# A change to a kernel

A Trainium2 kernel in raw Bass. Each change is traced through the code before it is run; then its result is given, and at the end why.

## The inputs

From the reference program:

~~~python
D_MODEL = 2048
BATCH = 1
SEQ = 256
DEPTH = 1
MLA_HEADS = 8
MLA_Q_RANK = 768
MLA_KV_RANK = 512
MLA_NOPE = 128
MLA_ROPE = 64
MLA_V = 128
ROPE_THETA = 10000.0
Q_BLOCK = 128
NSA_HEADS = 8
NSA_GROUPS = 2
NSA_HPG = NSA_HEADS // NSA_GROUPS
NSA_DK = 192
NSA_DV = 128
CMP_LEN = 32
CMP_STRIDE = 16
CMP_HIDDEN = 256
SLC_LEN = 64
SLC_TOPN = 16
WINDOW = 512
N_BRANCH = 3
NSA_Q_BLOCK = 64
REL_BUCKETS = 32
REL_MAX_DIST = 128
D_FF = 5632
EPS = 1e-6
MIX_WIDTH = MLA_HEADS * MLA_V + NSA_HEADS * NSA_DV
IN_SPLITS = (
    MLA_Q_RANK,
    MLA_KV_RANK,
    MLA_ROPE,
    NSA_HEADS * NSA_DK,
    N_BRANCH * NSA_GROUPS * NSA_DK,
    N_BRANCH * NSA_GROUPS * NSA_DV,
    NSA_HEADS * N_BRANCH,
)
D_IN = sum(IN_SPLITS)
kernel_name = 'hybrid_mla_nsa_macaron_adaln'
_drawn_inputs = setup_inputs
def setup_inputs(seed: int = 0) -> dict:
    key = jax.random.key(seed)
    keys = iter(jax.random.split(key, 40))
    L, D = DEPTH, D_MODEL
    def nrm(shape, s=1.0):
        return jax.random.normal(next(keys), shape, jnp.float32) * s
    def w(shape, fan_in, s=1.0):
        return nrm(shape, s * fan_in ** -0.5)
    def gain(shape):
        return 1.0 + nrm(shape, 0.02)
    return {
        'x': nrm((BATCH, SEQ, D)),
        'c': nrm((BATCH, D)),
        'w_ada': w((L, D, 9 * D), D, 0.5),
        'b_ada': nrm((L, 9 * D), 0.02),
        'norm_ffn1': gain((L, D)),
        'w1_gate': w((L, D, D_FF), D),
        'w1_up': w((L, D, D_FF), D),
        'w1_down': w((L, D_FF, D), D_FF),
        'norm_mix': gain((L, D)),
        'w_in': w((L, D, D_IN), D),
        'mla_q_norm': gain((L, MLA_Q_RANK)),
        'w_uq': w((L, MLA_Q_RANK, MLA_HEADS * (MLA_NOPE + MLA_ROPE)), MLA_Q_RANK),
        'mla_kv_norm': gain((L, MLA_KV_RANK)),
        'w_ukv': w((L, MLA_KV_RANK, MLA_HEADS * (MLA_NOPE + MLA_V)), MLA_KV_RANK),
        'pe_cmp_k': nrm((L, CMP_LEN, NSA_DK), 0.1),
        'w_cmp_k1': w((L, CMP_LEN * NSA_DK, CMP_HIDDEN), CMP_LEN * NSA_DK),
        'w_cmp_k2': w((L, CMP_HIDDEN, NSA_DK), CMP_HIDDEN),
        'pe_cmp_v': nrm((L, CMP_LEN, NSA_DV), 0.1),
        'w_cmp_v1': w((L, CMP_LEN * NSA_DV, CMP_HIDDEN), CMP_LEN * NSA_DV),
        'w_cmp_v2': w((L, CMP_HIDDEN, NSA_DV), CMP_HIDDEN),
        'rel_bias': nrm((REL_BUCKETS, NSA_HEADS), 0.1),
        'w_out': w((L, MIX_WIDTH, D), MIX_WIDTH),
        'norm_ffn2': gain((L, D)),
        'w2_gate': w((L, D, D_FF), D),
        'w2_up': w((L, D, D_FF), D),
        'w2_down': w((L, D_FF, D), D_FF),
        'norm_final': gain((D,)),
    }
def setup_inputs(seed=0):
    import zlib
    import numpy as np
    out = dict(_drawn_inputs(seed))
    spreads = {}
    factors = {'b_ada': 3.779,
     'norm_ffn1': 8.0,
     'norm_mix': 8.0,
     'mla_q_norm': 8.0,
     'mla_kv_norm': 8.0,
     'pe_cmp_k': 8.0,
     'w_cmp_k1': 3.644,
     'w_cmp_k2': 3.633,
     'pe_cmp_v': 40.092,
     'rel_bias': 24.502,
     'norm_ffn2': 23.001,
     'norm_final': 8.504}
    for name, (base, spread) in spreads.items():
        noise = np.random.default_rng([zlib.crc32(name.encode()), seed]).standard_normal(out[name].shape)
        drawn = base * np.exp(spread * noise) if base else spread * noise
        out[name] = __import__('jax').numpy.asarray(drawn.astype(out[name].dtype))
    for name, factor in factors.items():
        out[name] = (out[name] * factor).astype(out[name].dtype)
    return out
~~~

## The kernel

This version passes the check below. Parts that the changes do not touch are left out, as marked.

~~~python
from contextlib import ExitStack
import numpy as np
import concourse.bass as bass
from concourse import mybir
P = 128
F32 = mybir.dt.float32
F32R = mybir.dt.float32r
ALU = mybir.AluOpType
ACT = mybir.ActivationFunctionType
AX = mybir.AxisListType
D, SEQ, FF = 2048, 256, 5632
TT = SEQ // P
KD = D // P
KF = FF // P
CW = 512
Q_RANK, KV_RANK, ROPE, NOPE, VD = 768, 512, 64, 128, 128
HEADS = 8
DK = NOPE + ROPE
GROUPS, HPG = 2, 4
CMP_LEN, CMP_STRIDE, CMP_HID = 32, 16, 256
N_CMP = (SEQ - CMP_LEN) // CMP_STRIDE + 1
BUCKETS, MAX_DIST = 32, 128
EPS = 1e-6
# ... lines 24 to 26 left out
C_Q, C_KV, C_KR = 0, Q_RANK, Q_RANK + KV_RANK
C_NQ = C_KR + ROPE
C_NK = C_NQ + HEADS * DK
C_NV = C_NK + 3 * GROUPS * DK
C_NG = C_NV + 3 * GROUPS * VD
D_IN = C_NG + HEADS * 3
LAST_W = D_IN - (D_IN // CW) * CW
# ... lines 34 to 38 left out
STAGES = {"gu0": (FF // CW, KD), "dn0": (D // CW, KF // 2), "win": (D_IN // CW + 1, KD // 2),
          "uq": (HEADS * DK // CW, Q_RANK // P // 2), "ukv": (HEADS * 2 * P // CW, KV_RANK // P // 2),
          "wout": (D // CW, KD // 2), "gu1": (FF // CW, KD), "dn1": (D // CW, KF // 2)}
# ... lines 42 to 72 left out
    before, steps, uses, last, step = {}, {}, [0, 0], [None, None], 0
# ... lines 74 to 88 left out
class Unit:
    def __init__(self, stage, first, i=None, step=1, times=1):
        self.stage, self.first, self.i, self.step, self.times = stage, first, i, step, times
    def at(self, f):
        v = [f(self.first + r * self.step) for r in range(self.times)]
        if self.i is None or self.times == 1:
            return v[0]
        by = v[1] - v[0]
        assert all(b - a == by for a, b in zip(v, v[1:])), (self.stage, v)
        return self.i * by + v[0]
    def done(self, j):
        return self.at(lambda u: PANELS[self.stage, u, j][0] + 1)
    def slot(self, j):
        return PANELS[self.stage, self.first, j][3]
    def landed(self, j):
        return self.at(lambda u: 16 * PANELS[self.stage, u, j][1])
    def slot_free(self, j):
        if PANELS[self.stage, self.first, j][2] is None:
            return None
        return self.at(lambda u: PANELS[self.stage, u, j][2] + 1)
# ... lines 109 to 138 left out
def decoder_layer(nc, x, c, w_ada, b_ada, norm_ffn1, w1_gate, w1_up, w1_down, norm_mix, w_in,
# ... lines 140 to 154 left out
    out_t = out[0].rearrange("(t p) n -> p t n", p=P)
    with ExitStack() as ctx:
        def sb(name, shape, dt=F32, within=ctx):
            return within.enter_context(nc.sbuf_tensor(name, shape, dt))
        def sem(name):
            return ctx.enter_context(nc.semaphore(name))
        ident = sb("ident", [P, P])
        ones = sb("ones", [P, P])
        x_sb = sb("x_sb", [P, TT, D])
# ... lines 164 to 168 left out
        VROWS = {"ffn1": 0, "mix": 16, "ffn2": 32, "q": 48, "kv": 54, "c": 58}
# ... lines 170 to 173 left out
        stat = sb("stat", [P, 6, 4])
# ... lines 175 to 189 left out
        with ExitStack() as s:
            gate_b = sb("gate_b", [P, D], within=s)
            final_b = sb("final_b", [P, D], within=s)
# ... lines 193 to 215 left out
        with ExitStack() as s:
            proj = sb("proj", [P, TT, D_IN], within=s)
            q_mla = sb("q_mla", [P, TT, HEADS * DK], within=s)
            kT128 = sb("kT128", [P, 6, SEQ], within=s)
            kT64 = sb("kT64", [ROPE, 6, SEQ], within=s)
# ... lines 221 to 223 left out
            with ExitStack() as s2:
                kpe128 = sb("kpe128", [P, CMP_LEN, GROUPS * N_CMP], within=s2)
                kpe64 = sb("kpe64", [ROPE, CMP_LEN, GROUPS * N_CMP], within=s2)
                vpe = sb("vpe", [P, CMP_LEN, GROUPS * N_CMP], within=s2)
            kv_mla = sb("kv_mla", [P, TT, HEADS * 2 * P], within=s)
            with ExitStack() as s2:
# ... lines 230 to 232 left out
                peT = sb("peT", [P, 3, CMP_LEN], within=s2)
# ... lines 234 to 240 left out
        pe_sb = sb("pe_sb", [CMP_LEN, DK + VD])
        rstd_b = sb("rstd_b", [P, SEQ])
        x_sq = sb("x_sq", [P, TT, D // CW])
        cmp_p = norm_tmp
        o_nsa, o_mla = proj[:, :, 0:HEADS * VD], q_mla[:, :, 0:HEADS * VD]
        cmp_pT = kT128[:, 0:2, :]
        NSA = 2 * HEADS
        ps = ctx.enter_context(nc.psum_tensor("ps", [P, 8, CW], F32))
        T_BANK, ADA_BANK, MISC_BANK = 4, 6, 7
# ... lines 250 to 263 left out
        nrm = {n: {m: sem(f"{m}_{n}") for m in ("squares", "mean", "root", "xn_done", "turned", "tmp_done",
                                               "T_hi_done", "T_lo_done")}
               for n in ("ffn1", "mix", "ffn2", "mla", "o", "final")}
        gat = [{n: sem(f"{n}{f}") for n in ("diag_done", "gate_mm", "gate_b_done")} for f in range(3)]
        res = {n: {m: sem(f"{m}_{n}") for m in ("bank_read", "x_added")} for n in ("dn0", "wout", "dn1")}
        copied = {n: sem(f"copied_{n}") for n in ("win", "uq", "ukv")}
# ... lines 270 to 276 stand in the diff
                                 "cmp_turned", "cmp_copied", "cmp_pv", "cmp_o", "cmp_w_landed",
                                 "rope_landed")}
        final_done, final_b_landed, stored = sem("final_done"), sem("final_b_landed"), sem("stored")
        NORM_OF = {"gu0": "ffn1", "win": "mix", "gu1": "ffn2", "wout": "o"}
# ... lines 281 to 286 stand in the diff
        def shift_col(n, k):
            c = SHIFT_OF[n] * KD + k
            return mod_cols[:, c:c + 1]
        ada_by_pe = sem("ada_by_pe")
        def ada_use(q, p):
            return 2 * q + p // RING + 1 + (CMP_PANELS // RING if q >= LATE else 0)
        tile_done = sem("tile_done")
        TILE_BASE, n_units = {}, 0
        for stage in ("dn0", "win", "wout", "dn1"):
# ... lines 296 to 306 left out
        def _(sp):
            def load(U, j, src, width=CW):
                free = U.slot_free(j)
                if free is not None:
                    sp.wait_ge(lo_done, free)
                dst = raw[:, U.slot(j), :].rearrange("p (k n) -> p k n", k=2)[:, :, 0:width]
                sp.dma_start(dst, src).then_inc(raw_landed[U.slot(j)], 16)
            def columns(w, k, U, width=CW):
                return w[:, k:k + 2, bass.ds(U.at(lambda u: u * CW), width)]
            def load_ada(U, e, p):
                col = U.at(lambda u: ada_column(ADA_OF[U.stage, u][e][0]))
                q0, a = ADA_OF[U.stage, U.first][e]
                if p == 0:
                    if ADA_BEFORE[q0][1] is not None:
                        sp.wait_ge(acc_step, U.at(lambda u: ADA_BEFORE[ADA_OF[U.stage, u][e][0]][2]))
                    else:
                        sp.wait_ge(rows_set, 1)
                    sp.dma_start(b_row[0:1, a, :], b_ada[0:1, bass.ds(col * CW, CW)]).then_inc(b_landed[a], 16)
                if U.stage == "start":
                    r = U.first
                    if p % 2:
                        if U.first > 0 or p >= RING:
                            sp.wait_ge(ada_by_pe, r * 4 + (p - RING + 1) // 2)
                    elif U.first > 0 or p >= RING:
                        sp.wait_ge(acc_step, r * START_STEPS + (p - RING + 2 if p >= RING else p - RING + 1))
                elif q0 == LATE and p < RING:
                    sp.wait_ge(A["cw_used"], CMP_PANELS - RING + p + 1)
                elif U.stage == "gu0":
                    sp.wait_ge(acc_step, ada_steps(U, e, max(0, 2 * (p - RING + 1))))
                else:
                    sp.wait_ge(acc_step, ada_steps(U, e, 2 * (p - RING + 1)))
# ... lines 338 to 372 left out
            sp.wait_ge(copied["win"], 1)
            sp.dma_start(w2k[:, :, :], tiles(w_cmp_k2[0])).then_inc(A["cmp_w_landed"], 16)
            sp.dma_start(w2v[:, :, :], tiles(w_cmp_v2[0])).then_inc(A["cmp_w_landed"], 16)
# ... lines 376 to 381 left out
            for m in range(CMP_PANELS):
                l0 = m % 8 * 4
                if m < RING:
                    sp.wait_ge(acc_step, ADA_STEPS[LATE])
                else:
                    sp.wait_ge(A["cw_used"], m - RING + 1)
                rows, src = [(P, k1[0:P]), (ROPE, k1[P:DK]), (P, v1)][m // 8]
                sp.dma_start(ada_raw[0:rows, m % RING, :].rearrange("p (l n) -> p l n", l=4),
                             src[:, l0:l0 + 4, :]).then_inc(ada_landed[m % RING], 16)
                if m == RING:
                    sp.wait_ge(mm_done, Unit("win", STAGES["win"][0] - 1).done(KD // 2 - 1))
                    sp.dma_start(rope_sb[:, :, :, :], rope_c).then_inc(A["rope_landed"], 16)
                    sp.wait_ge(rev_stored, 16)
                    sp.dma_start(bias[:, :, :], bass.AP(tensor=bias_scratch, offset=P - 1,
                                                        ap=[[383, P], [P * 384, HEADS + 1], [1, SEQ]]))\
                        .then_inc(A["bias_landed"], 16)
            for i, (U, j, w) in enumerate(small[RING:]):
# ... lines 399 to 409 left out
            for U in units(sp, "wout", 1, STAGES["wout"][0]):
                load_unit(U, out_rows)
            load_unit(Unit("gu1", 0), gate_up(1))
            for a, b in ((1, 5), (5, STAGES["gu1"][0])):
                for U in units(sp, "gu1", a, b):
                    load_unit(U, gate_up(1))
            load_unit(Unit("dn1", 0), rows_of(down_w[1]))
            sp.wait_ge(gat[2]["gate_b_done"], 4)
            sp.dma_start(final_b[:, :], norm_final.rearrange("(a n) -> a n", a=1).broadcast_to([P, D]))\
# ... lines 419 to 430 stand in the diff
            pool.memset(ones[:, :], 1.0).then_inc(ones_set, 1)
            n_step = 0
            def rotate(t1, t2, cos, sin, tmp):
                nonlocal n_step
                for o, a, b in ((0, t1, cos), (1, t2, sin), (2, t1, sin), (3, t2, cos)):
                    pool.tensor_tensor(tmp[o], a, b, ALU.mult).then_inc(pool_step, 1)
# ... lines 437 to 442 left out
            def round_lo(n, r, T, k):
                pool.wait_ge(nrm[n]["T_hi_done"], r + 1)
                pool.tensor_tensor(T[1][:, k:k + 2, :].rearrange("p k n -> p (k n)"), norm_tmp[:, r % 2, :],
                                   T[0][:, k:k + 2, :].rearrange("p k n -> p (k n)").bitcast(F32), ALU.subtract)\
                    .then_inc(nrm[n]["T_lo_done"], 1)
            for r in range(KD // 2):
                round_lo("ffn1", r, (hT_hi, hT_lo), 2 * r)
            for r in range(5):
                round_lo("mla", r, cqT if r < 3 else ckvT, 2 * r if r < 3 else 2 * r - 6)
            half, hh = ROPE // 2, HEADS // 2
            pool.wait_ge(A["rope_landed"], 16)
            pool.wait_ge(mod_done, LATE)
            for t in range(TT):
                kr = proj[:, t, C_KR:C_KR + ROPE]
                rotate(kr[:, 0:half], kr[:, half:ROPE], rope_sb[:, t, 0, :], rope_sb[:, t, 1, :],
                       [rope_tmp[:, o, 0:half] for o in range(4)])
            pool.wait_ge(copied["uq"], 2 * STAGES["uq"][0])
# ... lines 460 to 466 left out
        def _(pe):
# ... lines 468 to 471 left out
            def panel(U, j, T, k, bank, first, last, width=CW, tile_ready=None):
# ... lines 473 to 475 left out
                for t in range(TT):
                    if tile_ready is not None:
                        tile_ready(t)
                    for kk in range(2):
                        mm = three(ps[:, bank + t, 0:width], T[0][:, k + kk, t * P:(t + 1) * P],
# ... lines 481 to 483 left out
                    if t == 0 and signal_tile:
                        mm.then_inc(tile_done, 1)
                mm.then_inc(mm_done, 1)
            def turn_ada(U, e):
                q = U.at(lambda u: ADA_OF[U.stage, u][e][0])
                a = ADA_OF[U.stage, U.first][e][1]
                pe.wait_ge(acc_step, ada_steps(U, e, START_STEPS if U.stage == "start" else KD))
                if not (U.stage == "start" and U.first == 0):
                    pe.wait_ge(mod_done, q)
                for b in range(4):
                    mm = pe.transpose(ps[:, ADA_BANK, b * P:(b + 1) * P], acc[:, a, b * P:(b + 1) * P], ident[:, :])
                mm.then_inc(acc_turned, 1)
            def start_ada(q, after):
                for p in (1, 3, 5, 7):
                    pe.wait_ge(ada_landed[p % RING], q * 32 + 16 * (p // RING + 1))
                    for kk in range(2):
                        k = 2 * p + kk
                        mm = pe.matmul(ps[0:1, ROW_BANK[q % 2], :], silu_c[:, k:k + 1],
# ... lines 502 to 505 left out
            def turn_norm(n, r, src):
# ... lines 507 to 513 left out
                for kk in range(2):
                    for t in range(TT):
                        dst = ps[:, T_BANK + r % nb, (kk * TT + t) * P:(kk * TT + t + 1) * P]
                        mm = pe.transpose(dst, src(2 * r + kk, t), ident[:, :])
# ... lines 518 to 520 left out
            def spread_rstd(n, bank):
                pe.wait_ge(nrm[n]["xn_done"], 1)
                for t in range(TT):
                    mm = pe.matmul(ps[:, bank, t * P:(t + 1) * P], ones[:, :], diag_r[:, t, :], start=True, stop=True)
# ... lines 525 to 580 left out
            pe.transpose(ps[:, MISC_BANK, 0:NV], v_rows[:, :], ident[0:NV, 0:NV]).then_inc(v_turned, 1)
# ... lines 582 to 584 left out
            def first_panel(j):
                if j % 2 == 0:
                    pe.wait_ge(nrm["ffn1"]["T_lo_done"], j // 2 + 1)
# ... lines 588 to 609 left out
            def first_rounds(n, src, added=None):
                for r in range(NBANKS[n]):
                    if added is not None:
                        pe.wait_ge(added, 2 * (r // 2) + 2)
                    turn_norm(n, r, src)
                    if r == 0 and n in RSTD_USE:
                        spread_rstd(n, MISC_BANK)
# ... lines 617 to 619 left out
            for U in units(pe, "dn0", 1, D // CW):
                down_unit(0, U)
            def project_in(U, width=CW):
                L = STAGES["win"][1]
                for j in range(L):
                    def tile_ready(t):
                        if j == 0 and U.first > 0:
                            pe.wait_ge(copied["win"], U.at(lambda u: 2 * (u - 1) + t + 1))
                        elif j == 0:
                            pe.wait_ge(res["dn0"]["bank_read"], 2 * (D // CW))
                    if U.first == 0:
                        rounds_ahead("mix", j)
                        pe.wait_ge(nrm["mix"]["T_lo_done"], j + 1)
                    panel(U, j, (hT_hi, hT_lo), 2 * j, 0, j == 0, j == L - 1, width, tile_ready)
                    if j == 0 and U.first > 0 and U.first % 2 == 0:
                        turn_ada(before(U), 0)
            pe.wait_ge(mod_done, ADA_OF["win", 1][0][0])
            first_rounds("mix", x_tile, res["dn0"]["x_added"])
# ... lines 638 to 661 stand in the diff
                                      proj[:, t, C_NV + g * VD:C_NV + (g + 1) * VD], ident[:, :])
            mm.then_inc(A["v_turned_c"], 1)
            pe.wait_ge(mod_done, LATE)
            for m in range(CMP_PANELS):
                which, l0 = m // 8, m % 8 * 4
                if m % 8 == 0:
                    pe.wait_ge(A["kpe_done"], (4, 8, 12)[which])
                pe.wait_ge(ada_landed[m % RING], 16 * (2 * LATE + m // RING + 1))
                blocks, rows = ((kpe128, P), (kpe64, ROPE), (vpe, P))[which]
                for l in range(4):
                    mm = pe.matmul(ps[0:GROUPS * N_CMP, 6 + which // 2, 0:CMP_HID], blocks[:, l0 + l, :],
                                   ada_raw[0:rows, m % RING, l * CMP_HID:(l + 1) * CMP_HID],
                                   start=m in (0, 16) and l == 0, stop=m in (15, 23) and l == 3)
                mm.then_inc(A["cw_used"], 1)
# ... lines 676 to 682 stand in the diff
            n = GROUPS * N_CMP
            def turn_hidden():
                pe.wait_ge(nrm["mla"]["tmp_done"], 5)
                pe.wait_ge(A["hid_done"], 2)
                for i in range(4):
                    mm = pe.transpose(ps[:, 4, i * 32:i * 32 + n], hid[:, i // 2, i % 2 * P:(i % 2 + 1) * P],
                                      ident[0:n, 0:n])
                mm.then_inc(A["hid_turned"], 1)
            def compressed_keys():
                pe.wait_ge(A["hidT_copied"], 1)
                pe.wait_ge(A["cmp_w_landed"], 32)
                for rows, c0 in ((P, 0), (ROPE, P)):
                    for i in range(2):
                        mm = pe.matmul(ps[0:rows, 5, c0 // 4:c0 // 4 + n], w2k[:, i, c0:c0 + rows], hidT[:, i, :],
                                       start=i == 0, stop=i == 1)
                mm.then_inc(A["kc_mm"], 1)
            def compressed_values():
                for g in range(GROUPS):
                    for h in range(HPG):
                        for i in range(2):
                            mm = pe.matmul(ps[32 * h:32 * h + N_CMP, 6 + g, h * VD:(h + 1) * VD],
                                           hidT[:, 2 + i, g * N_CMP:(g + 1) * N_CMP], w2v[:, i, :],
                                           start=i == 0, stop=i == 1)
                mm.then_inc(A["kc_mm"], 1)
            between_units = {("uq", 0): turn_hidden, ("uq", 1): compressed_keys, ("uq", 2): compressed_values}
            for stage, T, n0 in (("uq", cqT, 0), ("ukv", ckvT, 3)):
                for u in range(STAGES[stage][0]):
                    L = STAGES[stage][1]
                    b = 2 * ((u + (stage == "ukv")) % 2)
                    def tile_ready(t):
                        if u >= 2:
                            pe.wait_ge(copied[stage], 2 * (u - 2) + t + 1)
                        elif stage == "ukv":
                            pe.wait_ge(copied["uq"], 2 * (u + 1) + t + 1)
                        elif u == 1:
                            pe.wait_ge(A["kpe_done"], 12)
                    for j in range(L):
                        if u == 0:
                            pe.wait_ge(nrm["mla"]["T_lo_done"], n0 + j + 1)
                        panel(Unit(stage, u), j, T, 2 * j, b, j == 0, j == L - 1,
                              tile_ready=tile_ready if j == 0 else None)
# ... lines 724 to 729 stand in the diff
                mm = pe.transpose(ps[0:ROPE, T_BANK, t * P:(t + 1) * P], proj[:, t, C_KR:C_KR + ROPE], ident[:, :])
            mm.then_inc(A["kr_turned"], 1)
            pe.wait_ge(A["kc_copied"], 2)
            pe.wait_ge(A["vc_copied"], 2 * HPG)
            def turn_q(u):
# ... lines 735 to 743 left out
                if e == HEADS:
                    pe.wait_ge(A["cmp_read"], TT)
# ... lines 746 to 748 left out
                for t in range(TT):
                    cols = slice(t * P, (t + 1) * P)
                    cols2 = slice(SEQ + t * P, SEQ + (t + 1) * P)
                    if nsa:
                        q0 = C_NQ + h * DK
                        pe.transpose(ps[:, T_BANK, cols], proj[:, t, q0:q0 + NOPE], ident[:, :])
                        mm = pe.transpose(ps[0:ROPE, T_BANK, cols2], proj[:, t, q0 + NOPE:q0 + DK], ident[:, :])
                    else:
                        pe.transpose(ps[:, T_BANK, cols], q_mla[:, t, h * DK:h * DK + NOPE], ident[:, :])
                        pe.transpose(ps[:, T_BANK, cols2], kv_mla[:, t, h * 2 * P:h * 2 * P + P], ident[:, :])
                        mm = pe.transpose(ps[0:ROPE, T_BANK + 1, cols], q_mla[:, t, h * DK + NOPE:(h + 1) * DK],
                                          ident[:, :])
                mm.then_inc(A["q_turned"], 1)
            def score(u):
# ... lines 763 to 771 left out
                else:
                    pe.wait_ge(copied["ukv"], 2 * STAGES["ukv"][0])
                kx = (1 + u % 2) * GROUPS + h // HPG
                for t in range(TT):
                    w = (t + 1) * P
                    dst = ps[:, 2 + u % 2, t * P:t * P + w]
                    pe.matmul(dst, qkT[:, b, t * P:(t + 1) * P],
                              kT128[:, kx, 0:w] if nsa else qkT[:, b, SEQ:SEQ + w], start=True, stop=False)
                    mm = pe.matmul(dst, qrT[:, b, t * P:(t + 1) * P],
                                   kT64[:, kx, 0:w] if nsa else krT[:, 0:w], start=False, stop=True)
                mm.then_inc(A["scored"], 1)
                if nsa and u % 2 == 0:
                    g = h // HPG
                    for t in range(TT):
                        dst = ps[:, 5, t * SEQ + h * 32:t * SEQ + h * 32 + N_CMP]
                        pe.matmul(dst, qkT[:, b, t * P:(t + 1) * P], kc128[:, g * N_CMP:(g + 1) * N_CMP],
                                  start=True, stop=False)
                        mm = pe.matmul(dst, qrT[:, b, t * P:(t + 1) * P], kc64[:, g * N_CMP:(g + 1) * N_CMP],
                                       start=False, stop=True)
                    mm.then_inc(A["cmp_scored"], 1)
            def turn_p(u):
# ... lines 793 to 797 left out
                for b in range(3):
                    mm = pe.transpose(ps[:, 6 + u % 2, b * P:(b + 1) * P], probs[:, u % 2, b * P:(b + 1) * P],
                                      ident[:, :])
                mm.then_inc(A["p_turned"], 1)
            def times_v(u):
# ... lines 803 to 805 left out
                for t in range(TT):
                    for kt in range(t + 1):
# ... lines 808 to 812 left out
                        mm = pe.matmul(ps[:, u % 2, t * P:(t + 1) * P], probsT[:, u % 2, (t + kt) * P:(t + kt + 1) * P],
                                       v, start=kt == 0, stop=kt == t)
                mm.then_inc(A["pv_done"], 1)
            def turn_cmp():
                pe.wait_ge(A["qk_copied"], 2 * HEADS)
                pe.wait_ge(A["qr_copied"], HEADS)
                for t in range(TT):
                    pe.wait_ge(A["cmp_exped"], t + 1)
                    for g in range(GROUPS):
                        mm = pe.transpose(ps[:, T_BANK + t, g * P:(g + 1) * P], cmp_p[:, t, g * P:(g + 1) * P],
# ... lines 823 to 882 left out
        def _(act):
# ... lines 884 to 913 left out
            def round_hi(n, r, T, k):
# ... lines 915 to 920 left out
                if n == "ffn1":
                    for kk in range(2):
                        at = src[:, kk * SEQ:(kk + 1) * SEQ]
                        ins = act.activation(at, at, ACT.Identity, bias=shift_col(n, k + kk))
                    ins.then_inc(shifted, 1)
                    act.wait_ge(shifted, r + 1)
                if n in ("mix", "ffn2"):
                    for kk in range(2):
                        ins = act.activation(T[:, k + kk, :], src[:, kk * SEQ:(kk + 1) * SEQ], ACT.Identity,
                                             bias=shift_col(n, k + kk))
                else:
                    ins = act.activation(T[:, k:k + 2, :].rearrange("p k n -> p (k n)"), src, ACT.Copy)
# ... lines 933 to 999 left out
            copy_rstd("ffn1", T_BANK)
            for j in range(0, KD, 4):
# ... lines 1002 to 1005 left out
                if j == KD - 4:
# ... lines 1007 to 1015 left out
            for U in units(act, "dn0", 1, D // CW):
                down_unit(0, U)
            def project_in(U):
                for j in range(STAGES["win"][1]):
                    hi(U, j)
                    if j == 1:
                        copy_out("win", before(U), proj, 0)
            fresh_unit("mix", Unit("win", 0), 1, res["dn0"]["x_added"], Unit("dn0", D // CW - 1))
            for U in units(act, "win", 1, STAGES["win"][0] - 1, 2):
# ... lines 1025 to 1043 stand in the diff
            for i in range(2):
                act.wait_ge(A["cw_used"], (16, 24)[i])
                act.activation(hid[:, i, :], ps[0:GROUPS * N_CMP, 6 + i, 0:CMP_HID], ACT.Silu)\
                   .then_inc(A["hid_done"], 1)
            small_units = [("uq", u) for u in range(STAGES["uq"][0])] + [("ukv", u) for u in range(STAGES["ukv"][0])]
            def copy_small(i):
                stage, u = small_units[i]
                copy_out(stage, Unit(stage, u), q_mla if stage == "uq" else kv_mla, 2 * (i % 2))
            for i, (stage, u) in enumerate(small_units):
# ... lines 1053 to 1058 left out
            act.activation(krT[:, :], ps[0:ROPE, T_BANK, 0:SEQ], ACT.Copy).then_inc(A["kr_copied"], 1)
            def copy_q(u):
# ... lines 1061 to 1067 left out
                if nsa:
                    act.activation(qkT[:, e % 2, 0:SEQ], ps[:, T_BANK, 0:SEQ], ACT.Copy)
                    act.activation(qrT[:, e % 2, :], ps[0:ROPE, T_BANK, SEQ:2 * SEQ], ACT.Copy)\
                       .then_inc(A["qk_copied"], 1)
                else:
                    act.activation(qkT[:, e % 2, :], ps[:, T_BANK, :], ACT.Copy).then_inc(A["qk_copied"], 1)
            def exps(u):
                act.wait_ge(A["neg_done"], u + 1)
                for t in range(TT):
                    sl = slice(t * P, t * P + (t + 1) * P)
                    act.activation(probs[:, u % 2, sl], probs[:, u % 2, sl], ACT.Exp, bias=neg_max[:, u, t:t + 1],
                                   scale=SCALE, accum_out=row_sum[:, u, t:t + 1]).then_inc(A["exped"], 1)
            def copy_p(u):
# ... lines 1081 to 1083 left out
                act.activation(probsT[:, u % 2, :], ps[:, 6 + u % 2, 0:3 * P], ACT.Copy).then_inc(A["pT_copied"], 1)
            last = NSA + HEADS
            for s in range(last + 3):
# ... lines 1087 to 1095 left out
                if s == last:
                    for t in range(TT):
                        act.wait_ge(A["cmp_turned"], t + 1)
                        act.activation(cmp_pT[:, t, :], ps[:, T_BANK + t, 0:SEQ], ACT.Copy).then_inc(A["cmp_copied"], 1)
# ... lines 1100 to 1125 left out
        def _(dve):
            steps = 0
            def then_wait(ins):
                nonlocal steps
                steps += 1
                ins.then_inc(dve_step, 1)
                dve.wait_ge(dve_step, steps)
# ... lines 1133 to 1250 left out
            def gate_diag(f, c, seg):
                if c >= 2:
                    dve.wait_ge(gat[f]["gate_mm"], c - 1)
                for b in range(4):
                    col = seg * KD + 4 * c + b
                    ins = dve.tensor_scalar(norm_tmp[:, c % 2, b * P:(b + 1) * P], ident[:, :],
# ... lines 1257 to 1266 left out
            def first_features(i):
                cols = slice(4 * i, 4 * i + 4)
# ... lines 1269 to 1347 left out
            for U in units(dve, "dn0", 1, D // CW):
                down_unit(0, U)
            fresh_unit(Unit("win", 0), "mix", 4, 20, 1,
                       lambda: residual(Unit("dn0", D // CW - 1), gate_b))
            for U in units(dve, "win", 1, STAGES["win"][0] - 1, 2):
                for j in range(8):
                    lo(U, j)
                    ada_between(U, j)
                    if j == 3 and U.first % 2 == 0:
                        sum_ada(before(U), 0)
# ... lines 1358 to 1376 stand in the diff
                        blocks = src(g)[:, 16 * a:16 * a + 16 * N_CMP].rearrange("p (n b) -> p b n", b=16)
# ... lines 1378 to 1383 stand in the diff
                for t in range(TT):
                    at = proj[:, t, c0:c0 + w]
                    dve.tensor_scalar(at, at, stat[:, 5, 2 * i + t:2 * i + t + 1], None, ALU.mult)\
                       .then_inc(nrm["mla"]["xn_done"], 1)
            for j in range(STAGES["uq"][1]):
                lo(Unit("uq", 0), j)
            then_wait(dve.memset(v_cmp[:, :, :], 0.0))
            dve.wait_ge(A["gates_exp"], 1)
            then_wait(dve.tensor_scalar(gates[:, :, :], gates[:, :, :], 1.0, None, ALU.add))
            then_wait(dve.reciprocal(gates[:, :, :], gates[:, :, :]))
            for r in range(5):
                round_tmp("mla", r)
            n = GROUPS * N_CMP
# ... lines 1397 to 1400 left out
            def copy_keys():
                dve.wait_ge(A["kc_mm"], 1)
                dve.tensor_copy(kc128[:, :], ps[:, 5, 0:n]).then_inc(A["kc_copied"], 1)
                dve.tensor_copy(kc64[:, :], ps[0:ROPE, 5, 32:32 + n]).then_inc(A["kc_copied"], 1)
            def copy_values():
                dve.wait_ge(A["kc_mm"], 2)
                for g in range(GROUPS):
                    for h in range(HPG):
                        rows, cols = slice(32 * h, 32 * h + N_CMP), slice(h * VD, (h + 1) * VD)
                        dve.tensor_copy(v_cmp[rows, g, cols], ps[rows, 6 + g, cols]).then_inc(A["vc_copied"], 1)
# ... lines 1411 to 1420 left out
            def copy_qr(u):
                if u >= NSA:
# ... lines 1423 to 1425 left out
                    dve.tensor_copy(qrT[:, e % 2, :], ps[0:ROPE, T_BANK + 1, 0:SEQ]).then_inc(A["qr_copied"], 1)
            def maxima(u):
# ... lines 1428 to 1433 left out
                for t in range(TT):
                    sl = slice(t * P, t * P + (t + 1) * P)
# ... lines 1436 to 1439 left out
                dve.tensor_scalar(neg_max[:, u, :], row_max[:, u, :], -SCALE, None, ALU.mult).then_inc(A["neg_done"], 1)
            def outputs(u):
# ... lines 1442 to 1449 left out
                for t in range(TT):
                    dst, src = o[:, t, h * VD:(h + 1) * VD], ps[:, u % 2, t * P:(t + 1) * P]
                    if nsa and u % 2:
                        dve.wait_ge(A["o_done"], 2 * u)
                        ins = dve.scalar_tensor_tensor(dst, src, coef[:, u, t:t + 1], dst, ALU.mult, ALU.add)
                    else:
                        ins = dve.tensor_scalar(dst, src, coef[:, u, t:t + 1], None, ALU.mult)
# ... lines 1457 to 1475 left out
            def cmp_coef(t):
                s = cmp_stat[:, 2 + t, 0:HEADS]
                dve.wait_ge(A["cmp_exped"], t + 1)
                then_wait(dve.tensor_reduce(s, cmp_view(t, cmp_p[:, t, 0:SEQ]), AX.X, ALU.add))
                then_wait(dve.tensor_scalar(s, s, 1e-30, None, ALU.max))
                then_wait(dve.reciprocal(s, s))
                then_wait(dve.tensor_tensor(s, s, gates[:, t, :].rearrange("p (h b) -> p h b", b=3)[:, :, 0], ALU.mult))
            def cmp_outputs(t):
                for h in range(HEADS):
                    if h % HPG == 0:
                        dve.wait_ge(A["cmp_pv"], 2 * t + h // HPG + 1)
                    dst = o_nsa[:, t, h * VD:(h + 1) * VD]
# ... lines 1488 to 1525 left out
            for U in units(dve, "wout", 1, D // CW):
# ... lines 1527 to 1530 left out
            fresh_unit(Unit("gu1", 0), "ffn2", 7, LATE + 2, 2,
                       lambda: residual(Unit("wout", D // CW - 1), gate2))
            for a, b in ((1, 5), (5, FF // CW)):
                for U in units(dve, "gu1", a, b):
                    gate_up_unit(1, U)
            down_unit(1, Unit("dn1", 0))
            for U in units(dve, "dn1", 1, D // CW):
                down_unit(1, U)
# ... lines 1539 to 1549 stand in the diff
        "norm_final"]
_OUTS = [((1, SEQ, D), "float32")]
def kernel(**inputs):
    import numpy as _np
    import concourse.bacc as _bacc
    from concourse import mybir as _mybir
# ... lines 1556 to 1562 left out
    for i, (shape, dtype) in enumerate(_OUTS):
# ... lines 1564 to 1569 left out
~~~

## The check

Each version is built for the chip and then run in the instruction-level simulator with its race detector on. The run must end, and the outputs must be finite and agree with the reference within bounds. A version can fail by a data race, a semaphore race, a deadlock, NaN or inf, wrong values, a read of memory that it has not written, or a refusal by the build. The simulator fills memory that was never written with NaN and refuses most reads of bytes that still belong to an earlier tile.

## Change 1, to the kernel above

~~~diff
--- before.py
+++ after.py
@@ -270,7 +270,7 @@
         A = {n: sem(n) for n in ("bias_landed", "kr_turned", "kr_copied",
                                  "q_turned", "qk_copied", "qr_copied", "scored", "maxed", "neg_done", "exped",
                                  "p_turned", "pT_copied", "pv_done", "o_done",
-                                 "k_turned", "kT_copied", "v_turned_c", "pe_turned", "cmp_read",
+                                 "k_turned", "kT_copied", "kT64_copied", "v_turned_c", "pe_turned", "cmp_read",
                                  "kpe_done", "cw_used", "hid_done", "hid_turned", "hidT_copied",
                                  "kc_mm", "kc_copied", "vc_copied", "gates_exp",
                                  "gates_done", "cmp_scored", "cmp_ready", "cmp_exped",
@@ -281,6 +281,8 @@
         ada_after = {"gu0": 4, "dn0": 4, "win": 0, "gu1": 4}
         NBANKS = {"ffn1": 1, "mix": 3, "ffn2": 2, "mla": 2, "o": 3}
         ROW_BANK = (MISC_BANK, T_BANK + 1)
+        FINAL_PIECES = [(t, c) for t in range(TT) for c in range(D // CW)]
+        KEY_BANK = (T_BANK, 2, T_BANK)
         SHIFT_OF = {"ffn1": 0, "mix": 3, "ffn2": 6}
         RSTD_USE = {"ffn1": 1, "mix": 2, "ffn2": 3}
         rstd_mm, rstd_b_done, shifted = sem("rstd_mm"), sem("rstd_b_done"), sem("shifted")
@@ -419,12 +421,11 @@
                 .then_inc(final_b_landed, 16)
             for U in units(sp, "dn1", 1, STAGES["dn1"][0]):
                 load_unit(U, rows_of(down_w[1]))
-            for t in range(TT):
-                for h in range(2):
-                    sp.wait_ge(final_done, 2 * t + h + 1)
-                    sl = slice(h * D // 2, (h + 1) * D // 2)
-                    sp.dma_start(out_t[:, t, sl], x_sb[:, t, sl]).then_inc(stored, 16)
-            sp.wait_ge(stored, 16 * 2 * TT)
+            for i, (t, c) in enumerate(FINAL_PIECES):
+                sp.wait_ge(final_done, i + 1)
+                sl = slice(c * CW, (c + 1) * CW)
+                sp.dma_start(out_t[:, t, sl], x_sb[:, t, sl]).then_inc(stored, 16)
+            sp.wait_ge(stored, 16 * TT * (D // CW))
         @block.gpsimd
         def _(pool):
             pool.memset(b_row[:, :, :], 0.0).then_inc(rows_set, 1)
@@ -638,24 +639,27 @@
             project_in(Unit("win", 0))
             for U in units(pe, "win", 1, STAGES["win"][0] - 1, 2):
                 project_in(U)
-            project_in(Unit("win", STAGES["win"][0] - 1), LAST_W)
-            pe.wait_ge(copied["win"], 2 * (C_NV // CW + 1))
-            pe.wait_ge(nrm["mix"]["tmp_done"], KD // 2)
-            for r in range(3):
-                if r > 0:
-                    pe.wait_ge(A["kT_copied"], 2 * r)
+            def turn_keys(r):
                 for i in range(2):
                     for t in range(TT):
                         k0 = C_NK + (2 * r + i) * DK
                         cols = slice(i * SEQ + t * P, i * SEQ + (t + 1) * P)
-                        pe.transpose(ps[:, T_BANK, cols], proj[:, t, k0:k0 + P], ident[:, :])
-                        mm = pe.transpose(ps[0:ROPE, T_BANK + 1, cols], proj[:, t, k0 + P:k0 + DK], ident[:, :])
+                        pe.transpose(ps[:, KEY_BANK[r], cols], proj[:, t, k0:k0 + P], ident[:, :])
+                        mm = pe.transpose(ps[0:ROPE, KEY_BANK[r] + 1, cols], proj[:, t, k0 + P:k0 + DK], ident[:, :])
                 mm.then_inc(A["k_turned"], 1)
             id32 = ident[0:CMP_LEN, 0:CMP_LEN]
-            pe.transpose(ps[:, 3, 0:32], pe_sb[:, 0:P], id32)
-            pe.transpose(ps[0:ROPE, 3, 32:64], pe_sb[:, P:DK], id32)
-            pe.transpose(ps[:, 3, 64:96], pe_sb[:, DK:DK + VD], id32).then_inc(A["pe_turned"], 1)
-            pe.wait_ge(copied["win"], 2 * STAGES["win"][0])
+            pe.transpose(ps[:, MISC_BANK, 0:32], pe_sb[:, 0:P], id32)
+            pe.transpose(ps[0:ROPE, MISC_BANK, 32:64], pe_sb[:, P:DK], id32)
+            pe.transpose(ps[:, MISC_BANK, 64:96], pe_sb[:, DK:DK + VD], id32).then_inc(A["pe_turned"], 1)
+            pe.wait_ge(copied["win"], 2 * ((C_NV - 1) // CW + 1))
+            pe.wait_ge(nrm["mix"]["tmp_done"], KD // 2)
+            turn_keys(0)
+            turn_keys(1)
+            project_in(Unit("win", STAGES["win"][0] - 1), LAST_W)
+            pe.wait_ge(A["kT_copied"], 2)
+            pe.wait_ge(A["kT64_copied"], 2)
+            turn_keys(2)
+            pe.wait_ge(copied["win"], 2 * ((C_NV + GROUPS * VD - 1) // CW + 1))
             for g in range(GROUPS):
                 for t in range(TT):
                     mm = pe.transpose(ps[:, 2, g * SEQ + t * P:g * SEQ + (t + 1) * P],
@@ -676,7 +680,8 @@
                 if m % 3 == 2 and m >= 8 and m < 23:
                     r = (m - 8) // 3
                     if r == 0:
-                        pe.wait_ge(A["kT_copied"], 6)
+                        pe.wait_ge(A["kT_copied"], 3)
+                        pe.wait_ge(A["kT64_copied"], 3)
                         pe.wait_ge(nrm["mla"]["xn_done"], 4)
                     c0 = C_Q if r < 3 else C_KV - 6 * P
                     turn_norm("mla", r, lambda k, t: proj[:, t, c0 + k * P:c0 + (k + 1) * P])
@@ -724,6 +729,7 @@
                     if (stage, u) in between_units:
                         between_units[stage, u]()
             turn_ada(Unit("late", 0), 0)
+            pe.wait_ge(copied["win"], 2 * STAGES["win"][0])
             pe.wait_ge(pool_step, 6 * TT)
             pe.wait_ge(A["hidT_copied"], 1)
             for t in range(TT):
@@ -1025,19 +1031,23 @@
                 project_in(U)
             last_in = Unit("win", STAGES["win"][0] - 1)
             project_in(last_in)
+            def copy_keys(r):
+                act.wait_ge(A["k_turned"], r + 1)
+                act.activation(kT128[:, 2 * r:2 * r + 2, :].rearrange("p k n -> p (k n)"), ps[:, KEY_BANK[r], :],
+                               ACT.Copy).then_inc(A["kT_copied"], 1)
+            copy_keys(0)
+            copy_keys(1)
+            for i, (c0, w) in enumerate(((C_Q, Q_RANK), (C_KV, KV_RANK))):
+                for t in range(TT):
+                    act.activation(q_mla[:, t, c0:c0 + w], proj[:, t, c0:c0 + w], ACT.Square,
+                                   accum_out=stat[:, 0, 2 * i + t:2 * i + t + 1]).then_inc(nrm["mla"]["squares"], 1)
             for j in range(STAGES["uq"][1]):
                 hi(Unit("uq", 0), j)
             copy_out("win", last_in, proj, 0, LAST_W)
-            for r in range(3):
-                act.wait_ge(A["k_turned"], r + 1)
-                act.activation(kT128[:, 2 * r:2 * r + 2, :].rearrange("p k n -> p (k n)"), ps[:, T_BANK, :],
-                               ACT.Copy).then_inc(A["kT_copied"], 1)
+            copy_keys(2)
+            act.wait_ge(copied["win"], 2 * STAGES["win"][0])
             act.activation(gates[:, :, :], proj[:, :, C_NG:D_IN], ACT.Exp, scale=-1.0).then_inc(A["gates_exp"], 1)
             load_root_table()
-            for i, (c0, w) in enumerate(((C_Q, Q_RANK), (C_KV, KV_RANK))):
-                for t in range(TT):
-                    act.activation(q_mla[:, t, c0:c0 + w], proj[:, t, c0:c0 + w], ACT.Square,
-                                   accum_out=stat[:, 0, 2 * i + t:2 * i + t + 1]).then_inc(nrm["mla"]["squares"], 1)
             root("mla", 4)
             for r in range(5):
                 round_hi("mla", r, cqT[0] if r < 3 else ckvT[0], 2 * r if r < 3 else 2 * r - 6)
@@ -1358,19 +1368,11 @@
             U = Unit("win", STAGES["win"][0] - 1)
             for j in range(8):
                 lo(U, j)
-            for r in range(3):
+            def copy_rope_keys(r):
                 dve.wait_ge(A["k_turned"], r + 1)
-                dve.tensor_copy(kT64[:, 2 * r:2 * r + 2, :].rearrange("p k n -> p (k n)"), ps[0:ROPE, T_BANK + 1, :])\
-                   .then_inc(A["kT_copied"], 1)
-            dve.wait_ge(A["pe_turned"], 1)
-            for i, rows in enumerate((P, ROPE, P)):
-                ins = dve.tensor_copy(peT[0:rows, i, :], ps[0:rows, 3, 32 * i:32 * i + 32])
-            then_wait(ins)
-            dve.wait_ge(A["kT_copied"], 6)
-            for i, (rows, dst, src) in enumerate(((P, kpe128, lambda g: kT128[:, g, :]), (ROPE, kpe64, lambda g: kT64[:, g, :]),
-                                                  (P, vpe, lambda g: ps[:, 2, g * SEQ:(g + 1) * SEQ]))):
-                if i == 2:
-                    dve.wait_ge(A["v_turned_c"], 1)
+                dve.tensor_copy(kT64[:, 2 * r:2 * r + 2, :].rearrange("p k n -> p (k n)"), ps[0:ROPE, KEY_BANK[r] + 1, :])\
+                   .then_inc(A["kT64_copied"], 1)
+            def add_position(i, rows, dst, src):
                 for g in range(GROUPS):
                     for a in range(2):
                         ls = slice(16 * a, 16 * a + 16)
@@ -1378,6 +1380,19 @@
                         dve.tensor_tensor(dst[:, ls, g * N_CMP:(g + 1) * N_CMP], blocks,
                                           peT[0:rows, i, ls].unsqueeze(2).broadcast_to([rows, 16, N_CMP]), ALU.add)\
                            .then_inc(A["kpe_done"], 1)
+            copy_rope_keys(0)
+            copy_rope_keys(1)
+            dve.wait_ge(A["pe_turned"], 1)
+            for i, rows in enumerate((P, ROPE, P)):
+                ins = dve.tensor_copy(peT[0:rows, i, :], ps[0:rows, MISC_BANK, 32 * i:32 * i + 32])
+            then_wait(ins)
+            dve.wait_ge(A["kT_copied"], 1)
+            add_position(0, P, kpe128, lambda g: kT128[:, g, :])
+            dve.wait_ge(A["kT64_copied"], 1)
+            add_position(1, ROPE, kpe64, lambda g: kT64[:, g, :])
+            copy_rope_keys(2)
+            dve.wait_ge(A["v_turned_c"], 1)
+            add_position(2, P, vpe, lambda g: ps[:, 2, g * SEQ:(g + 1) * SEQ])
             dve.wait_ge(nrm["mla"]["squares"], 4)
             rstd("mla", [(0, TT, Q_RANK), (TT, 2 * TT, KV_RANK)])
             for i, (c0, w) in enumerate(((C_Q, Q_RANK), (C_KV, KV_RANK))):
@@ -1539,11 +1554,10 @@
             residual(Unit("dn1", D // CW - 1), gate_b)
             x_rstd("final")
             dve.wait_ge(final_b_landed, 16)
-            for t in range(TT):
-                for h in range(2):
-                    sl = slice(h * D // 2, (h + 1) * D // 2)
-                    dve.scalar_tensor_tensor(x_sb[:, t, sl], x_sb[:, t, sl], stat[:, 5, t:t + 1], final_b[:, sl],
-                                             ALU.mult, ALU.mult).then_inc(final_done, 1)
+            for t, c in FINAL_PIECES:
+                sl = slice(c * CW, (c + 1) * CW)
+                dve.scalar_tensor_tensor(x_sb[:, t, sl], x_sb[:, t, sl], stat[:, 5, t:t + 1], final_b[:, sl],
+                                         ALU.mult, ALU.mult).then_inc(final_done, 1)
 _INS = ["x", "c", "w_ada", "b_ada", "norm_ffn1", "w1_gate", "w1_up", "w1_down", "norm_mix", "w_in",
         "mla_q_norm", "w_uq", "mla_kv_norm", "w_ukv", "pe_cmp_k", "w_cmp_k1", "w_cmp_k2", "pe_cmp_v",
         "w_cmp_v1", "w_cmp_v2", "rel_bias", "w_out", "norm_ffn2", "w2_gate", "w2_up", "w2_down",
~~~

### Trace

1. Hunks in order.
   - The semaphore dict gains `kT64_copied`.
   - `FINAL_PIECES` (8 pairs) and `KEY_BANK = (4, 2, 4)` are added.
   - SP stores eight 512-column pieces on `final_done` and `stored`.
   - PE puts key turns 0 and 1 before win unit 9 and turn 2 after it. The position transposes go from bank 3 to bank 7, and the `copied["win"]` waits change.
   - The PE wait at m=8 becomes 3 and 3.
   - PE gains a `copied["win"]` wait after the late `turn_ada`.
   - ACT gets `copy_keys(r)`, squares moved earlier, and a new wait before the gates.
   - DVE gets `copy_rope_keys`, `add_position` and a new order.
   - DVE writes eight final pieces.

2. Column numbers: `C_KV`=768, `C_KR`=1280, `C_NQ`=1344, `C_NK`=2880, `C_NV`=4032, `C_NG`=4800, `D_IN`=4824. Win has 10 units and `LAST_W`=216. Does `2 * ((C_NV - 1) // CW + 1)` cover every key column? 4031//512=7, so the wait is 16, meaning units 0 to 7. Keys occupy 2880 to 4031, so they are covered. The v wait is 2*(4287//512+1)=18, meaning units 0 to 8, which end at column 4608. The two v groups end at 4288, also covered.

3. Could the wait for 16 deadlock before unit 9? ACT copies `before(U)` at j==1, so unit 7 is copied inside `project_in(8)`, whose PE side is already issued. The wait is met without unit 9. PE unit 9 at j==0 waits for 2*8+t+1, that is 17 and 18. ACT supplies these at j==1 of `project_in(last_in)`, ahead of `copy_keys(0)`. If ACT's later `hi(9, j)` or DVE's `lo(9, j)` needs operand slots freed by unit 9 matmuls, PE can run them, because turns 0 and 1 wait on neither engine's key copies. Only afterwards does PE wait for `kT_copied` 2 and `kT64_copied` 2. No cycle appears.

4. Banks for the key turns. r=0 writes banks 4 and 5, r=1 writes 2 and 3, r=2 writes 4 and 5. Are 4 and 5 free of the mix rounds? `tmp_done` at `KD // 2` = 8 precedes the turns. Are 2 and 3 free of dn0? Win unit 0 waited for `res["dn0"]["bank_read"]` at 8. Win panels use banks 0 and 1. Turn 2 follows both copy waits, so ACT has read banks 4 and 2 and DVE has read 5 and 3. The v transposes into bank 2 follow the same waits. The skill page "PSUM — Partial Sum Buffer" makes simultaneous access to one bank and quadrant by two engines an error, even for two reads. Here ACT reads `KEY_BANK[r]` while DVE reads `KEY_BANK[r] + 1`, always a different bank.

5. The position transposes go to bank 7 ahead of the new waits. Who else uses bank 7? `spread_rstd(n, MISC_BANK)` does for mix, and its result must be consumed before mix rounds finish scaling. Win unit 0 waited for mix `T_lo_done` up to 8, so those consumers finished long before unit 8 ended. `turn_ada` writes bank 6; `ROW_BANK` rows belong to the start stage. The next printed writer of bank 7 is m=16, behind `kpe_done` 12, and DVE copied bank 7 into `peT` before any `kpe_done`. The line that loads `pe_sb`, and the wait on its landing, are left out. Its name has its own storage, and the move is by one unit only; nothing printed ties the landing to unit 9.

6. The removed PE wait for `copied["win"]` 20 also protected banks 0 and 1 for uq unit 0, whose `tile_ready` waits for nothing at u=0. Can uq overwrite unit 9's result? The panel first waits for mla `T_lo_done` 1. Pool raises that after `T_hi_done`, and ACT's `round_hi("mla", 0)` is issued after `act.wait_ge(copied["win"], 2 * STAGES["win"][0])`, now 20. The chain from copy-out to PE is intact. For uq u=1, banks 2 and 3 were released by `kpe_done` 12 and `kT64_copied` 2.

7. Does anything read columns from 4608 upward before 20? The ACT gates read 4800 to 4823 behind the new wait. Attention's v reads come after PE's new wait for 20. The mla key columns 1280 to 1343 belong to unit 2.

8. ACT squares now run before the last copy-out. They read proj columns 0 to 1279, units 0 to 2. `k_turned` 1 comes after PE saw 16 copies, so the reads have a semaphore path even on one engine. They write `q_mla` scratch and `stat[:, 0, 0:4]`; the mix statistics there were consumed before the mix rounds. DVE rescales proj only after `squares` 4. `q_mla` is allocated beside `proj` in the same stack, and hT, live in both FFN and win phases, cannot share that region while proj is being filled. uq copy-outs overwrite the scratch later on ACT, after the mla matmuls, which themselves depend on the squares.

9. DVE. `add_position(0)` reads `kT128[:, 0:2]`, written by ACT's r=0 copy and guarded by `kT_copied` 1. `add_position(1)` reads `kT64[:, 0:2]`, guarded by `kT64_copied` 1. With one incrementing engine each, a value of 1 can mean only r=0; the earlier joint count is gone. `peT` is behind `then_wait`. `copy_rope_keys(2)` waits for `k_turned` 3, which PE reaches after `kT64_copied` 2, already raised. The v part waits for `v_turned_c`. `kpe_done` still steps 4, 8, 12. These writes may now overlap PE's unit 9, but kpe and `peT` are scratch of the inner mixer stack and PE reads hT and weight slots there.

10. At m=8 PE needs `kT_copied` 3, `kT64_copied` 3 and `xn_done` 4. ACT's third copy comes after last copy-out, which needs only unit 9. DVE's scaling needs v and squares, both issued earlier, and ACT's `root("mla", 4)`, which comes after the third copy. Banks 4 and 5 are then free for mla rounds. m=0 needs `kpe_done` 4, reachable as well.

11. Names: ACT's `copy_keys(r)` and DVE's `copy_keys()` are local to different functions. `KEY_BANK` is defined ahead of the engine blocks. Operand shapes match: 512 PSUM columns against two key rows of 256; `ps[0:ROPE, ...]` against `kT64`.

12. Final pieces: DVE raises `final_done` 1 to 8 in the (t, c) order SP uses. Each piece reads and writes only its own 512 columns with `stat[:, 5, t]`. `stored` is awaited only at its total, 16*2*4=128, so shared increments cannot satisfy it early.

13. The riskiest new access is uq unit 0 writing banks 0 and 1 without PE's former wait. It is closed by ACT's wait on `copied["win"]` 20 ahead of `round_hi`. The remaining doubt is the unseen landing wait for `pe_sb` and any unseen old-count wait on `kT_copied`. The forecast is that the version should pass.

Verdict before the run: it passes the check (chance of passing: 87 in 100).

### Result

The version passed the check.

## Why change 1 passed

A near version failed with a data race:

~~~text
RaceCondition: Single-core race (core 0)
READ(proj) without proper synchronization with prior op WRITE(proj) which is Activation instruction #496, but this READ is only synchronized with Activation instructions through #488.
Prior Instruction I-7345 : ACT Activation wait:S[tile_done]>=14 out=[dt.float32@proj_set+4608:[[9648, 128], [1, 216]]] in=[dt.float32@ps_set:[[4096, 128], [1, 216]], 0, 1, 0] func=ActivationFunctionType.Copy  update:S[copied_win]++1
Current Instruction I-7350 : ACT Activation out=[dt.float32@gates_set:[[48, 128], [1, 48]]] in=[dt.float32@proj_set+4800:[[9648, 128], [4824, 2], [1, 24]], 0, -1, 0] func=ActivationFunctionType.Exp  update:S[gates_exp]++1
~~~

From that version to this one:

~~~diff
--- before.py
+++ after.py
@@ -1046,4 +1046,5 @@
             copy_out("win", last_in, proj, 0, LAST_W)
             copy_keys(2)
+            act.wait_ge(copied["win"], 2 * STAGES["win"][0])
             act.activation(gates[:, :, :], proj[:, :, C_NG:D_IN], ACT.Exp, scale=-1.0).then_inc(A["gates_exp"], 1)
             load_root_table()
~~~

The weakest place is ACT reading what ACT wrote. `copy_out("win", last_in, proj, 0, LAST_W)` writes `proj` from column 4608 for 216 columns, and the gates `Exp` reads columns 4800 to 4823.

In the old kernel `copy_out` came before all three key copies. PE's third turn waited on `pe.wait_ge(A["kT_copied"], 2 * r)`, with r=2, so on ACT copies issued after `copy_out`. ACT then waited for `k_turned` 3, which ordered the gates read by a round trip.

The change puts `copy_keys(0)` and `copy_keys(1)` before `copy_out`, and of ACT's key copies PE's third turn now needs only those. `k_turned` 3 therefore says nothing about the last copy-out. The near version's message shows exactly this: the copy is ACT instruction #496, the read is synchronized only through #488, and the pair is I-7345 and I-7350.

`act.wait_ge(copied["win"], 2 * STAGES["win"][0])` waits for 20, which includes the last unit's two copies. The deciding rule comes from the message: program order on ACT does not count as synchronization. The VectorE page likewise reports stale same-engine reads, including a ScalarE accumulator output used as the next `scale`.

The other moves hold by their printed waits: 16 and 18 on `copied["win"]`, `KEY_BANK` with separate copy counters, and eight ordered final pieces.

The trace in hindsight. The forecast was right. Step 7 decided it, with "behind the new wait"; it did not trace the old round trip through `k_turned` that the reorder removed. Step 13 ranked uq's write to banks 0 and 1 as riskiest, but the same wait's direct job is the gates read. Recounted: 16, 18, 20, units 0 to 2 for squares, 128 for `stored`.

Steps 5, 8 and 9 rested partly on left-out lines: the `pe_sb` landing, the use of `stat`, and how the scratch stacks share memory. The pass settles for the simulator the two doubts of step 13, the `pe_sb` wait and old counts on `kT_copied`. On a chip: not run.

To carry over. When copies on one engine are moved ahead of a write, check whether a later same-engine read of that write was ordered only by a round trip through those copies, and whether a wait on the write's own semaphore now stands before the read.
